# A change to a kernel

A Trainium2 kernel in Tile. Each change is traced through the code before it is run; then its result is given, and at the end why.

## The inputs

From the reference program:

~~~python
D_MODEL = 1024
BATCH = 1
SEQ = 2048
DEPTH = 2
CTX_LEN = 256
GRID_W = 64
ROPE_THETA = 10000.0
NORM_EPS = 1e-6
A_HEADS = 8
A_KV_HEADS = 2
A_HEAD_DIM = 64
A_WIDTH = A_HEADS * A_HEAD_DIM
WINDOW = 128
WBLK = 128
B_WIDTH = 512
CONV_W = 3
C_HEADS = 8
C_NOPE = 64
C_ROPE = 32
C_VDIM = 64
C_KV_LORA = 256
C_Q_LORA = 768
C_WIDTH = C_HEADS * C_VDIM
QBLK = 128
M_HEADS = 4
M_QK = 64
M_V = 128
M_WIDTH = M_HEADS * M_V
M_CHUNK = 64
E_GATE = A_WIDTH + B_WIDTH
O_GATE = C_WIDTH + M_WIDTH
E_COLS = (A_KV_HEADS * A_HEAD_DIM, A_KV_HEADS * A_HEAD_DIM,
          A_WIDTH,
          B_WIDTH, B_WIDTH, B_WIDTH,
          E_GATE)
E_CTX_COLS = sum(E_COLS[:2])
E_IN = sum(E_COLS)
O_COLS = (C_KV_LORA, C_ROPE,
          M_HEADS * M_QK, M_WIDTH, 4 * M_HEADS,
          C_Q_LORA,
          M_HEADS * M_QK, M_WIDTH,
          O_GATE)
O_CTX_COLS = sum(O_COLS[:5])
O_IN = sum(O_COLS)
N_EVEN = (DEPTH + 1) // 2
N_ODD = DEPTH // 2
_drawn_inputs = setup_inputs
def setup_inputs(seed: int = 0) -> dict:
    key = jax.random.key(seed)
    ks = jax.random.split(key, 24)
    nrm = lambda k, shape, s: jax.random.normal(k, shape, jnp.float32) * s
    d = D_MODEL
    return {
        'x': nrm(ks[0], (BATCH, SEQ, d), 1.0),
        'c': nrm(ks[1], (BATCH, d), 1.0),
        'ctx': nrm(ks[2], (BATCH, CTX_LEN, d), 1.0),
        'c_ctx': nrm(ks[3], (d,), 1.0),
        'mod_w': nrm(ks[4], (DEPTH, d, 3 * d), 0.5 * d ** -0.5),
        'mod_b': nrm(ks[5], (DEPTH, 3 * d), 0.02),
        'pre_norm_w': 1.0 + nrm(ks[6], (DEPTH, d), 0.05),
        'post_norm_w': 1.0 + nrm(ks[7], (DEPTH, d), 0.05),
        'e_w_in': nrm(ks[8], (N_EVEN, d, E_IN), d ** -0.5),
        'e_sink': nrm(ks[9], (N_EVEN, A_HEADS), 0.5),
        'e_conv_w': nrm(ks[10], (N_EVEN, CONV_W, B_WIDTH), CONV_W ** -0.5),
        'e_w_out': nrm(ks[11], (N_EVEN, E_GATE, d), E_GATE ** -0.5),
        'o_w_in': nrm(ks[12], (N_ODD, d, O_IN), d ** -0.5),
        'o_q_norm_w': 1.0 + nrm(ks[13], (N_ODD, C_Q_LORA), 0.05),
        'o_kv_norm_w': 1.0 + nrm(ks[14], (N_ODD, C_KV_LORA), 0.05),
        'o_w_uq': nrm(ks[15], (N_ODD, C_Q_LORA, C_HEADS * (C_NOPE + C_ROPE)), C_Q_LORA ** -0.5),
        'o_w_ukv': nrm(ks[16], (N_ODD, C_KV_LORA, C_HEADS * (C_NOPE + C_VDIM)), C_KV_LORA ** -0.5),
        'o_i_bias': nrm(ks[17], (N_ODD, 2, M_HEADS), 0.1),
        'o_f_bias': jnp.linspace(3.0, 6.0, M_HEADS, dtype=jnp.float32) + nrm(ks[18], (N_ODD, 2, M_HEADS), 0.1),
        'o_head_norm_w': 1.0 + nrm(ks[19], (N_ODD, M_WIDTH), 0.05),
        'o_w_out': nrm(ks[20], (N_ODD, O_GATE, d), O_GATE ** -0.5),
    }
def setup_inputs(seed=0):
    import zlib
    import numpy as np
    out = dict(_drawn_inputs(seed))
    spreads = {}
    factors = {'e_sink': 8.0,
     'o_q_norm_w': 8.0,
     'o_kv_norm_w': 8.0,
     'o_i_bias': 8.0,
     'o_head_norm_w': 4.669}
    for name, (base, spread) in spreads.items():
        noise = np.random.default_rng([zlib.crc32(name.encode()), seed]).standard_normal(out[name].shape)
        drawn = base * np.exp(spread * noise) if base else spread * noise
        out[name] = jnp.asarray(drawn.astype(out[name].dtype))
    for name, factor in factors.items():
        out[name] = (out[name] * factor).astype(out[name].dtype)
    return out
~~~

## The kernel

This version passes the check below. Parts that the changes do not touch are left out, as marked.

~~~python
from contextlib import ExitStack
import numpy as np
import concourse.bass as bass
import concourse.tile as tile
from concourse import mybir
from concourse.masks import make_identity
from concourse._compat import with_exitstack
F32 = mybir.dt.float32
F32R = mybir.dt.float32r
BF16 = mybir.dt.bfloat16
AF = mybir.ActivationFunctionType
ALU = mybir.AluOpType
AX = mybir.AxisListType
PSUM = bass.MemoryType.PSUM
NCTX, NLAT, D = 256, 2048, 1024
NTOK = NCTX + NLAT
NT = NTOK // 128
KD = D // 128
# ... lines 19 to 23 left out
def tile_hybrid(ctx: ExitStack, tc: tile.TileContext, I, out, dbg=None, stages=None, pre=None):
    nc = tc.nc
    V, A, G, T, S = nc.vector, nc.scalar, nc.gpsimd, nc.tensor, nc.sync
# ... lines 27 to 33 left out
    def mm(o, l, r, start, stop):
        T.matmul(o, l, r, start=start, stop=stop)
    def mm3(o, terms, start=True, stop=True):
        n = len(terms)
        for i, (lh, ll, rh, rl) in enumerate(terms):
            mm(o, lh, rh, start and i == 0, False)
            mm(o, lh, rl, False, False)
            mm(o, ll, rh, False, stop and i == n - 1)
    def transpose(o, src, idn):
        T.matmul(o, src, idn, is_transpose=True, start=True, stop=True)
    const = ctx.enter_context(tc.tile_pool(name="const", bufs=1))
# ... lines 45 to 49 left out
    sT = const.tile([128, KD, 2], F32, tag="sT", name="sT")
    A_col = [const.tile([128, KD, 2], F32, tag=f"A{l}", name=f"A{l}") for l in range(2)]
    B_col = [const.tile([128, KD, 2], F32, tag=f"B{l}", name=f"B{l}") for l in range(2)]
    g_col = [const.tile([128, KD, 2], F32, tag=f"g{l}", name=f"g{l}") for l in range(2)]
# ... lines 54 to 57 left out
    x1_d = scratch("x1_d", [NTOK, D])
# ... lines 59 to 61 left out
    zT_d = scratch("zT_d", [D, NLAT])
# ... lines 63 to 66 left out
    v_d = scratch("v_d", [8, 128, NT, 128])
    g1T_d = scratch("g1T_d", [D, NLAT])
    mgT_d = scratch("mgT_d", [16, NTOK])
    c_d = scratch("c_d", [128, 2, NT, 2, 130])
    rr_d = scratch("rr_d", [2, 4, NTOK])
    ap_d = scratch("ap_d", [2, 4, 3, NT])
    MODB, PRE, POST = 0, 24, 32
    CONVW, QN, KVN, HN = 80, 92, 98, 100
    def params():
        with tc.tile_pool(name="par", bufs=1) as sp, tc.tile_pool(name="par_ps", bufs=1, space=PSUM) as pp:
            rows = sp.tile([128, 128], F32, name="rows")
            cond = sp.tile([16, 128], F32, name="cond")
            A.dma_start(cond[:8], I["c"][0].rearrange("(r p) -> r p", p=128))
            A.dma_start(cond[8:], I["c_ctx"].rearrange("(r p) -> r p", p=128))
            srcs = []
            for l in range(2):
                srcs += [
                    (40 * l + MODB, 24, I["mod_b"][l].rearrange("(r p) -> r p", p=128)),
                    (40 * l + PRE, 8, I["pre_norm_w"][l].rearrange("(r p) -> r p", p=128)),
                    (40 * l + POST, 8, I["post_norm_w"][l].rearrange("(r p) -> r p", p=128)),
                ]
            srcs += [
                (CONVW, 12, I["e_conv_w"][0].rearrange("j (r p) -> (j r) p", p=128)),
                (QN, 6, I["o_q_norm_w"][0].rearrange("(r p) -> r p", p=128)),
                (KVN, 2, I["o_kv_norm_w"][0].rearrange("(r p) -> r p", p=128)),
                (HN, 4, I["o_head_norm_w"][0].rearrange("(r p) -> r p", p=128)),
            ]
            for i, (r, n, s) in enumerate(srcs):
                (A, G)[i % 2].dma_start(rows[r : r + n, :], s)
            ps = pp.tile([128, 16], F32, name="cond_t")
            transpose(ps, cond, ident[:16, :16])
            A.activation(sT, ps.rearrange("p (j k) -> p k j", j=2), AF.Silu)
# ... lines 99 to 128 stand in the diff
        wide = lambda ap: ap[:, :, None].to_broadcast([128, ap.shape[1], 2])
        if part == 2:
            V.tensor_add(g_col[l], mt, wide(mod[:, 16:24]))
            V.tensor_mul(g_col[l], g_col[l], wide(cols[:, 40 * l + POST : 40 * l + POST + 8]))
        else:
            o = 4 * part
            V.tensor_add(B_col[l][:, o : o + 4], mt[:, 0:4, :], wide(mod[:, o : o + 4]))
            a = A_col[l][:, o : o + 4]
            V.tensor_add(a, mt[:, 4:8, :], wide(mod[:, 8 + o : 12 + o]))
            V.scalar_tensor_tensor(a, a, 1.0, wide(cols[:, 40 * l + PRE + o : 40 * l + PRE + o + 4]),
                                   op0=ALU.add, op1=ALU.mult)
    def steps_of(gen, n):
        return [lambda: next(gen, None)] * n
    def drain(gen):
        for _ in gen:
            pass
    def merged(*lists):
        n = max(len(l) for l in lists)
        res = []
        for i in range(n):
            for l in lists:
                res += l[len(l) * i // n : len(l) * (i + 1) // n]
        return res
    def alongside(main, side, n):
        i = k = 0
        for _ in main:
            i += 1
            while k < len(side) and k < len(side) * i // n:
                side[k]()
                k += 1
        for f in side[k:]:
            f()
    def run_part(gen, n, side):
        k = 0
        for i in range(n):
            next(gen, None)
# ... lines 165 to 172 left out
    def hT_steps(l, tiles, hi, lo, t0, xsrc, xp, pp, halves=False, nx=4):
        st = {}
        def norm(a):
            def f():
                for t in tiles[a : a + 2]:
                    x = xp.tile([128, D], F32, tag="hx", name="hx", bufs=nx)
                    S.dma_start(x, xsrc(t))
                    jk = xp.tile([128, D], BF16, tag="hjk", name="hjk", bufs=1)
                    ms = xp.tile([128, 1], F32, tag="hms", name="hms", bufs=4)
                    A.activation(jk, x, AF.Square, accum_out=ms)
                    r = rstd_of(xp, ms, 1, 1.0 / D, "hr")
# ... lines 184 to 205 left out
        ns = [norm(a) for a in range(0, n, 2)]
        ts = [[tr(a, k) for k in range(0, KD, 2)] for a in range(0, n, 2)]
        if halves:
            return ns, [f for t in ts for f in t[:2]], [f for t in ts for f in t[2:]]
        res = ns[:2]
        for i, t in enumerate(ts):
            res += t
            if i + 2 < len(ns):
                res.append(ns[i + 2])
        return res
    def load_w(wsrc, pieces, wp, wmax=256):
        n = sum(p[1] for p in pieces)
        raw = wp.tile([128, KD, wmax], F32, tag="wraw", name="wraw")
        hi = wp.tile([128, KD, wmax], F32R, tag="whi", name="whi", bufs=2)
        lo = wp.tile([128, KD, wmax], F32R, tag="wlo", name="wlo", bufs=2)
        o = 0
        for c0, m in pieces:
            S.dma_start(raw[:, :, o : o + m], wsrc[:, c0 : c0 + m].rearrange("(k p) n -> p k n", p=128))
            o += m
        for k in range(0, KD, 4):
            A.activation(hi[:, k : k + 4, :n], raw[:, k : k + 4, :n], AF.Copy)
            (V if k else G).tensor_sub(lo[:, k : k + 4, :n], raw[:, k : k + 4, :n], f32(hi[:, k : k + 4, :n]))
        return hi, lo
    def rope(sp, dst, ps, cos, sin, hd, tag, width=0):
        _, a, h, _ = ps.shape
# ... lines 231 to 244 left out
    def xsrc0(t):
        return I["ctx"][0, t * 128 : (t + 1) * 128, :] if t < 2 else I["x"][0, (t - 2) * 128 : (t - 1) * 128, :]
    def layer0_in(be):
        with ExitStack() as es:
            hp = es.enter_context(tc.tile_pool(name="a_h", bufs=2, reuse_waits="tile"))
            wp = es.enter_context(tc.tile_pool(name="a_w", bufs=3, reuse_waits="tile"))
            xp = es.enter_context(tc.tile_pool(name="a_x", bufs=2, reuse_waits="tile"))
            op = es.enter_context(tc.tile_pool(name="a_o", bufs=2, reuse_waits="tile"))
            cp = es.enter_context(tc.tile_pool(name="a_c", bufs=1, reuse_waits="tile"))
            pp = es.enter_context(tc.tile_pool(name="a_ps", bufs=4, space=PSUM))
            cosA = cp.tile([128, 16, 32], F32, name="cosA")
            sinA = cp.tile([128, 16, 32], F32, name="sinA")
            A.dma_start(cosA, I["cosA"])
            A.dma_start(sinA, I["sinA"])
            ucar = cp.tile([128, 4, 2], F32, name="ucar")
            gcar = cp.tile([128, 4, 1], F32, name="gcar")
            w_in = I["e_w_in"][0]
            def new_h(p, i):
                return [p.tile([128, KD, NB * 128], F32R, tag=f"h{i}{j}", name=f"h{i}{j}", bufs=1) for j in range(2)]
            def block(b, hi, lo):
                t0 = b * NB
                segs = [(0, 256, 1), (256, 512, 258)] if b == 0 else [(0, 384, 2), (384, 384, 386)]
                def acc():
                    return pp.tile([128, 512], F32, tag="acc", name="acc")
                def fm(whi, wlo, m, n0, n, ks=range(KD), ps=None):
                    ps = ps or acc()
                    ms = slice(m * 128, (m + 1) * 128)
                    mm3(ps[:, :n], [(whi[:, k, ms], wlo[:, k, ms], hi[:, k, n0 : n0 + n], lo[:, k, n0 : n0 + n])
                                    for k in ks], ks[0] == 0, ks[-1] == KD - 1)
                    return ps[:, :n]
                def gate_a(f, early=False):
                    whi, wlo = load_w(w_in, [(2304 + f * 128, 256)], wp)
                    parts = [(m, n0, n) for m in range(2) for n0, n, _ in segs]
                    half = {}
                    if early:
                        for p in parts:
                            half[p] = acc()
                            fm(whi, wlo, *p, range(4), half[p])
                        yield
                    for m, n0, n in parts:
                        ps = fm(whi, wlo, m, n0, n, range(4, KD), half[m, n0, n]) if early else fm(whi, wlo, m, n0, n)
# ... lines 286 to 291 left out
                for wi, c0 in enumerate((0, 256, 512)):
                    whi, wlo = load_w(w_in, [(c0, 256)], wp)
                    for a in range(0, NB, 2):
                        ps = pp.tile([128, 2, 256], F32, tag="acc", name="acc")
                        for i in range(2):
                            sl = slice((a + i) * 128, (a + i + 1) * 128)
                            mm3(ps[:, i, :], [(hi[:, k, sl], lo[:, k, sl], whi[:, k, :], wlo[:, k, :]) for k in range(KD)])
# ... lines 299 to 312 left out
                for f in range(4):
# ... lines 314 to 324 left out
                            V.memset(u[:, 770:771], 0.0)
                    whi, wlo = load_w(w_in, [(1280 + f * 128, 128), (1792 + f * 128, 128)], wp)
                    for n0, n, p0 in segs:
                        A.activation(u[:, p0 : p0 + n], fm(whi, wlo, 0, n0, n), AF.Copy)
                        yield
                    for n0, n, p0 in segs:
                        V.tensor_mul(u[:, p0 : p0 + n], u[:, p0 : p0 + n], fm(whi, wlo, 1, n0, n))
                        yield
                    whi, wlo = load_w(w_in, [(2304 + 512 + f * 128, 128), (768 + f * 128, 128)], wp)
                    for n0, n, p0 in segs:
                        A.activation(gg[:, p0 - 1 : p0 - 1 + n], fm(whi, wlo, 0, n0, n), AF.Silu)
                        yield
                    for n0, n, p0 in segs:
                        V.tensor_mul(gg[:, p0 - 1 : p0 - 1 + n], gg[:, p0 - 1 : p0 - 1 + n], fm(whi, wlo, 1, n0, n))
                        yield
                    no = 769 if b == 2 else 768
                    cw = [cols[:, CONVW + 4 * j + f : CONVW + 4 * j + f + 1] for j in range(3)]
                    V.tensor_scalar_mul(cv[:, :no], u[:, 0:no], cw[0])
                    V.scalar_tensor_tensor(cv[:, :no], u[:, 1 : no + 1], cw[1], cv[:, :no], op0=ALU.mult, op1=ALU.add)
                    V.scalar_tensor_tensor(cv[:, :no], u[:, 2 : no + 2], cw[2], cv[:, :no], op0=ALU.mult, op1=ALU.add)
                    G.tensor_mul(cv[:, :no], cv[:, :no], gg[:, :no])
                    fs = slice(f * 128, (f + 1) * 128)
                    if b == 0:
                        V.tensor_copy(ucar[:, f, :], u[:, 768:770])
                        V.tensor_copy(gcar[:, f, :], gg[:, 768:769])
                        G.dma_start(gb_d[fs, 0:256], cv[:, 0:256])
                        G.dma_start(gb_d[fs, 256 : 256 + 511], cv[:, 257:768])
                    else:
                        V.tensor_copy(ucar[:, f, :], u[:, 768:770])
                        V.tensor_copy(gcar[:, f, :], gg[:, 768:769])
                        G.dma_start(gb_d[fs, t0 * 128 - 1 : t0 * 128 - 1 + no], cv[:, :no])
                for f in range(0 if b else 2, 4, 2):
# ... lines 357 to 381 stand in the diff
        def step(j, k):
            def f():
                ps = pp.tile([128, 512], F32, tag=tag, name="gps", bufs=2)
                for i in range(4):
                    mm(ps[:, i * 128 : (i + 1) * 128], g_col[l][:, k + i, j : j + 1].to_broadcast([128, 128]), ident, True, True)
                A.activation(res[j][:, k * 128 : (k + 4) * 128], ps, AF.Copy)
            return f
        return res, [step(j, k) for j in js for k in (0, 4)]
    def load_wout(wsrc, sp, new_raw, ks):
        hi = {k: sp.tile([128, D], F32R, name=f"wohi{k}") for k in ks}
        lo = {k: sp.tile([128, D], F32R, name=f"wolo{k}") for k in ks}
        def step(k):
            def f():
                raw = new_raw()
                S.dma_start(raw, wsrc[k * 128 : (k + 1) * 128, :])
                A.activation(hi[k], raw, AF.Copy)
                G.tensor_sub(lo[k], raw, f32(hi[k]))
            return f
        return (hi, lo), [step(k) for k in ks]
    def out_proj(gh, gl, wo, grow, xs, dst, sp, pp, nb=1):
        st = {}
        def step(n, k0):
            def f():
                cs = slice(n * 512, (n + 1) * 512)
                if k0 == 0:
                    if n == 0:
                        st["y"] = sp.tile([128, D], F32, tag="y", name="y", bufs=nb)
                        st["ms"] = sp.tile([128, 2], F32, tag="yms", name="yms", bufs=2)
                        st["xr"] = sp.tile([128, D], F32, tag="xr", name="xr", bufs=nb)
                        S.dma_start(st["xr"], xs)
                    st[n] = pp.tile([128, 512], F32, tag="Y", name="Y", bufs=nb)
                ps, y, ms = st[n], st["y"], st["ms"]
                for k in range(k0, k0 + 2):
                    mm(ps, gh[:, k, :], wo[0][k][:, cs], k == 0, False)
                    mm(ps, gh[:, k, :], wo[1][k][:, cs], False, False)
                    mm(ps, gl[:, k, :], wo[0][k][:, cs], False, k == KD - 1)
                if k0 + 2 < KD:
# ... lines 419 to 426 left out
                r = rstd_of(sp, m1, 1, 1.0 / D, "yr")
                for c in (slice(0, 512), slice(512, D)):
# ... lines 429 to 432 left out
        return [step(n, k) for n in range(2) for k in range(0, KD, 2)]
    def attn_setup(be, xp, ps):
        kp = be.enter_context(tc.tile_pool(name="b_k", bufs=1, side="right", reuse_waits="tile"))
# ... lines 436 to 446 left out
        S.dma_start(sink, I["e_sink"][0][None].to_broadcast([128, 8]))
# ... lines 448 to 451 left out
        part = kp.tile([128, 8], BF16, name="part")
        for i in range(3):
            V.tensor_copy(part, sink)
            V.tensor_copy(sink3[32 * i : 32 * i + 1, :], part[32 * i : 32 * i + 1, :])
            if i < 2:
                V.tensor_sub(sink, sink, part)
# ... lines 458 to 485 left out
        def raw():
            return xp.tile([128, D], F32, tag="hx", name="bx", bufs=6)
        def tps(a):
            return ps.tile([128, 512], F32, tag="tp", name="btp", bufs=2)[:, : a * 128].rearrange("p (a n) -> p a n", a=a)
        def kv_step(t):
            def f():
                x = raw()
# ... lines 493 to 495 left out
        wo, wo_steps = load_wout(I["e_w_out"][0], kp, raw, range(1))
        steps = [kv_step(t) for t in range(2 + RING)] + [lambda: prep_q(2, raw()[:, :512], qs0, tps(4))] + g_steps + wo_steps
        return steps, (idb, msk, ones, sink3, (Kc, Kr, Vc, Vr), qs0, prep_kv, prep_q, grow, wo)
    RING = 6
    def layer0_attn(held):
        with ExitStack() as es:
            tl = dict(reuse_waits="tile")
            sp = es.enter_context(tc.tile_pool(name="b_s", bufs=2, **tl))
            wp = es.enter_context(tc.tile_pool(name="b_w", bufs=1, **tl))
            yp = es.enter_context(tc.tile_pool(name="b_y", bufs=2, **tl))
            pp = es.enter_context(tc.tile_pool(name="b_ps", bufs=2, space=PSUM, **tl))
            idb, msk, ones, sink3, (Kc, Kr, Vc, Vr), qs0, fill_kv, fill_q, grow, wo = held
            def prep_kv(t):
                fill_kv(t, sp.tile([128, 256], F32, tag="kv", name="kv"), sp.tile([128, 2, 2, 64], F32, tag="kk", name="kk"),
                        pp.tile([128, 2, 128], F32, tag="T", name="Tk"))
            def prep_q(t):
                qs = sp.tile([128, 2, 4, 128], F32R, tag="qs", name="qs")
                fill_q(t, sp.tile([128, 512], F32, tag="q", name="q"), qs, pp.tile([128, 4, 128], F32, tag="T", name="Tq"))
# ... lines 514 to 519 left out
            def score(t, g, hh, qs, Ps):
# ... lines 521 to 524 left out
                s = pp.tile([128, 1024], F32, tag="S", name="S", bufs=2)
                mm(s[:, 255:256], ones, sink3[:, h : h + 1], True, True)
                mm(s[:, 256:512], qh, Kc[:, g, 0, :], True, False)
                mm(s[:, 256:512], qh, Kc[:, g, 1, :], False, True)
                if t >= 2:
# ... lines 530 to 536 left out
                    for j, r, n in runs:
# ... lines 538 to 543 left out
                        for i, op in enumerate(ops):
                            mm(*op, i == 0, i == len(ops) - 1)
# ... lines 546 to 554 left out
            def pv_steps(t, g, Ps, at):
                kts = keys(t)[0]
                st = {}
                def tr(j):
                    def f():
                        if j == 0:
                            st["O"] = pp.tile([128, 4, 128], F32, tag="O", name="O", bufs=1)
                        tp = pp.tile([128, 512], F32, tag="T", name="Tp")
# ... lines 563 to 571 left out
                def pv(j):
# ... lines 573 to 575 left out
                    mm(of, v, st[j][0], j == 0, False)
                    mm(of, v, st[j][1], False, j == len(kts) - 1)
                def last():
                    O = st["O"]
                    for j in range(max(0, len(kts) - 2), len(kts)):
                        pv(j)
                    ol = sp.tile([64, 4, 128], F32, tag="ol", name="ol", bufs=1)
                    A.activation(ol, O[64:128], AF.Copy)
                    for e in range(2):
                        V.tensor_add(at[64 * e : 64 * e + 64, 2 * g : 2 * g + 2, :], O[0:64, e::2, :], ol[:, e::2, :])
                return [tr(j) for j in range(len(kts))] + [last]
            def gate(t, at):
                gh = yp.tile([128, KD, 128], F32R, tag="gh", name="gh")
                gl = yp.tile([128, KD, 128], F32R, tag="gl", name="gl")
                gb = sp.tile([128, 4, 128], F32, tag="gb", name="gb")
                S.dma_start(gb, gb_d[:, t * 128 : (t + 1) * 128].rearrange("(f p) n -> p f n", p=128))
                za = sp.tile([128, 4, 128], F32, tag="za", name="za", bufs=1)
                S.dma_start(za, za_d[:, t * 128 : (t + 1) * 128].rearrange("(f p) n -> p f n", p=128))
                split(gh[:, 4:, :], gl[:, 4:, :], gb)
                V.tensor_mul(at, at, za)
                return gh, gl
            def gate2(gg, at):
                split(gg[0][:, :4, :], gg[1][:, :4, :], at)
            more, wo_steps = load_wout(I["e_w_out"][0], wp, lambda: yp.tile([128, D], F32, tag="woraw", name="woraw", bufs=2),
                                       range(1, KD))
            for i in range(2):
                wo[i].update(more[i])
            seq = list(range(2, 10)) + [0, 1] + list(range(10, NT))
            prepared = set(range(2 + RING))
            def need(i):
                r = []
                for kt in keys(seq[i])[0] if i < NT else []:
                    if kt not in prepared:
                        prepared.add(kt)
                        r.append(lambda kt=kt: prep_kv(kt))
                return r
# ... lines 612 to 618 stand in the diff
                    Ps = {}
                    main = [lambda hh=hh, qs=qs, Ps=Ps, g=g, t=t: score(t, g, hh, qs, Ps) for hh in range(4)]
                    side = list(pv_q)
                    if g == 0:
# ... lines 623 to 629 stand in the diff
                            gg = gate(seq[n - 1], at_prev)
                            extra.append(lambda gg=gg, a=at_prev: gate2(gg, a))
                        if n + 1 < NT:
                            def nq(t=seq[n + 1]):
# ... lines 634 to 640 stand in the diff
                at_prev = at
                if n + 1 < NT:
                    qs = nonlocal_q[0]
            merge(pv_q, op_steps(seq[NT - 2], gg))
            gg = gate(seq[NT - 1], at_prev)
            gate2(gg, at_prev)
            for f in op_steps(seq[NT - 1], gg):
                f()
    def layer1_in(ue):
        with ExitStack() as es:
            tl = dict(reuse_waits="tile")
            xp = es.enter_context(tc.tile_pool(name="c_x", bufs=2, **tl))
            hp = es.enter_context(tc.tile_pool(name="c_h", bufs=1, **tl))
            op = es.enter_context(tc.tile_pool(name="c_o", bufs=4, **tl))
            wes = ExitStack()
            wp = [wes.enter_context(tc.tile_pool(name="c_w", bufs=3, **tl))]
            pp = es.enter_context(tc.tile_pool(name="c_ps", bufs=4, space=PSUM, **tl))
            right = dict(bufs=1, side="right", **tl)
            hp1 = tc.tile_pool(name="c_h1", **right)
            w_in = I["o_w_in"][0]
            WM = 264
            def new_h(p, i):
                return [p.tile([128, KD, NB * 128], F32R, tag=f"h{i}{j}", name=f"h{i}{j}", bufs=1) for j in range(2)]
            def xsrc1(t):
                return x1_d[t * 128 : (t + 1) * 128, :]
            def block(b, hi, lo):
                t0 = b * NB
                chunks = [(c, min(WM, 1840 - c)) for c in range(0, 1840, WM)] + [(2096, 256), (2352, 256)]
                for c0, n in chunks:
                    whi, wlo = load_w(w_in, [(c0, n)], wp[0], WM)
                    for a in range(NB):
                        t = t0 + a
                        m = min(n, 1072 - c0) if t < 2 else n
                        if m <= 0:
                            continue
                        ps = pp.tile([128, 512], F32, tag="acc", name="acc")
                        sl = slice(a * 128, (a + 1) * 128)
                        mm3(ps[:, :m], [(hi[:, k, sl], lo[:, k, sl], whi[:, k, :m], wlo[:, k, :m]) for k in range(KD)])
                        o = op.tile([128, WM], F32, tag="o", name="o")
                        ts = slice(t * 128, (t + 1) * 128)
                        if c0 < 1840:
                            V.tensor_copy(o[:, :m], ps[:, :m])
                            S.dma_start(p1_d[ts, c0 : c0 + m], o[:, :m])
                        else:
                            A.activation(o[:, :m], ps[:, :m], AF.Sigmoid)
                            S.dma_start(mo_d[(t - 2) * 128 : (t - 1) * 128, c0 - 2096 : c0 - 2096 + m], o[:, :m])
                        yield
                segs = [(256, 512)] if b == 0 else [(0, 384), (384, 384)]
                wn, wm = (256, WM) if b < 2 else (128, 128)
                for c0 in list(range(1840, 2096, wn)) + list(range(2608, 3632, wn)):
                    whi, wlo = load_w(w_in, [(c0, wn)], wp[0], wm)
                    for m in range(wn // 128):
                        for n0, n in segs:
                            ps = pp.tile([128, 512], F32, tag="acc", name="acc")
                            ms = slice(m * 128, (m + 1) * 128)
                            mm3(ps[:, :n], [(whi[:, k, ms], wlo[:, k, ms], hi[:, k, n0 : n0 + n], lo[:, k, n0 : n0 + n])
                                            for k in range(KD)])
                            o = op.tile([128, 512], F32, tag="oz", name="oz", bufs=2)
                            l0 = t0 * 128 + n0 - NCTX
                            if c0 < 2096:
                                A.activation(o[:, :n], ps[:, :n], AF.Copy)
                                r = c0 - 1840 + m * 128
                                S.dma_start(mqT_d[r : r + 128, l0 : l0 + n], o[:, :n])
                            else:
                                A.activation(o[:, :n], ps[:, :n], AF.Silu)
                                r = c0 - 2608 + m * 128
                                S.dma_start(zT_d[r : r + 128, l0 : l0 + n], o[:, :n])
                            yield
            def hT(b, h):
                return hT_steps(1, list(range(b * NB, (b + 1) * NB)), *h, b * NB, xsrc1, xp, pp)
            with hp1 as q:
                h0, h1 = new_h(hp, 0), new_h(q, 1)
                for f in hT(0, h0):
                    f()
                alongside(block(0, *h0), hT(1, h1), 54)
                h2 = new_h(hp, 0)
                alongside(block(1, *h1), hT(2, h2), 70)
            last = block(2, *h2)
            with tc.tile_pool(name="u_kv", **right) as q:
                run_part(last, 54, [lambda: None] * 4 + kv_steps(q, xp, pp))
            wes.close()
            wp[0] = es.enter_context(tc.tile_pool(name="c_w2", bufs=2, **tl))
            uw = ue.enter_context(tc.tile_pool(name="u_w", **right))
            uc = ue.enter_context(tc.tile_pool(name="u_q", **right))
            early, *us = uq_steps(uw, xp, uc)
            with tc.tile_pool(name="u_g", **right) as q:
                run_part(last, 20, merged([lambda: None] * 2 + steps_of(gates(q, pp), 24), [lambda: None] * 4 + early))
            drain(last)
        return us
    def split(hi, lo, src, eng=None):
        A.activation(hi, src, AF.Copy)
        (eng or G).tensor_sub(lo, src, f32(hi))
    def merge(*lists):
        for f in merged(*lists):
            f()
    def kv_steps(wp, xp, pp):
        cosC = wp.tile([128, 16, 16], F32, name="cosC")
        sinC = wp.tile([128, 16, 16], F32, name="sinC")
        S.dma_start(cosC, I["cosC"])
        S.dma_start(sinC, I["sinC"])
        ukv = {}
        for k in range(2):
            raw = xp.tile([128, D], F32, tag="hx", name="ukvraw", bufs=4).rearrange("p (h d) -> p h d", d=128)
            S.dma_start(raw, I["o_w_ukv"][0][k * 128 : (k + 1) * 128, :].rearrange("p (h d) -> p h d", d=128))
            for nm, o in (("k", 0), ("v", 64)):
                hi = wp.tile([128, 8, 64], F32R, name=f"ukv{nm}h{k}")
                lo = wp.tile([128, 8, 64], F32R, name=f"ukv{nm}l{k}")
                split(hi, lo, raw[:, :, o : o + 64])
                ukv[nm, k] = (hi.rearrange("p h d -> p (h d)"), lo.rearrange("p h d -> p (h d)"))
        st = {}
        def norm(t):
            def f():
                x = st[t] = xp.tile([128, D], F32, tag="hx", name="kvx", bufs=4)
# ... lines 754 to 758 left out
                if t >= 2:
                    four = lambda ap: ap.rearrange("p (a h d) -> p a h d", a=1, h=1)
                    rope(wp, four(x[:, 800:832]), four(x[:, 256:288]),
                         cosC[:, t - 2 : t - 1, :], sinC[:, t - 2 : t - 1, :], 16, "rk")
            return f
        def tr(t):
            def f():
                x = st[t]
                if t % 2 == 0:
                    st["n", t] = (wp.tile([128, 2, 256], F32R, tag="ckh", name="ckh", bufs=2),
                                  wp.tile([128, 2, 256], F32R, tag="ckl", name="ckl", bufs=2),
                                  wp.tile([32, 2, 256], F32R, tag="kro", name="kro", bufs=2))
# ... lines 771 to 785 left out
        def val(t):
            def f():
                hi, lo, _ = st["n", t - t % 2]
# ... lines 789 to 792 left out
                vo = wp.tile([128, 8, 128], F32R, tag="vo", name="vo", bufs=2)
# ... lines 794 to 796 left out
        def key(t, a):
            def f():
                hi, lo, _ = st["n", t]
                o = wp.tile([128, 2, 2, 256], F32R, tag="kn", name="kn", bufs=2)
# ... lines 801 to 808 left out
        ns = [norm(t) for t in range(NT)]
        res = ns[:2]
        late = []
        for t in range(0, NT, 2):
            res += ns[t + 2 : t + 4] + [tr(t), tr(t + 1)] + late
            late = [val(t), val(t + 1), key(t, 0), key(t, 2)]
        return res + late
    def uq_steps(wp, xp, cp):
        cosC = wp.tile([128, 16, 16], F32, name="cosC")
        sinC = wp.tile([128, 16, 16], F32, name="sinC")
        S.dma_start(cosC, I["cosC"])
        S.dma_start(sinC, I["sinC"])
        uq = {}
        early = []
        def weights(k):
            raw = xp.tile([128, D], F32, tag="hx", name="uqraw", bufs=4)[:, :768]
            for nm, n in (("n", 64), ("r", 32)):
                hi = wp.tile([128, 8, n], F32R, name=f"uq{nm}h{k}")
                lo = wp.tile([128, 8, n], F32R, name=f"uq{nm}l{k}")
                uq[nm, k] = (hi.rearrange("p h d -> p (h d)"), lo.rearrange("p h d -> p (h d)"))
            def ld():
                S.dma_start(raw, I["o_w_uq"][0][k * 128 : (k + 1) * 128, :])
            def f():
                r = raw.rearrange("p (h d) -> p h d", d=96)
# ... lines 833 to 857 left out
        def tr(t, a):
            def f():
# ... lines 860 to 863 left out
                hi, lo, _ = st["n", t - t % 2]
                sl = slice(t % 2 * 128, t % 2 * 128 + 128)
                tp = pp.tile([128, 512], F32, tag="T", name="tp", bufs=2)[:, :384].rearrange("p (k n) -> p k n", k=3)
# ... lines 867 to 872 left out
        def rot(t):
            def f():
                hi, lo, _ = st["n", t - t % 2]
# ... lines 876 to 881 left out
        def rot_T(t):
            def f():
                qro = st["n", t - t % 2][2]
                sl = slice(t % 2 * 128, t % 2 * 128 + 128)
                tp = pp.tile([128, 512], F32, tag="T", name="tpr", bufs=2)[:, :256].rearrange("p (k n) -> p k n", k=2)
# ... lines 887 to 896 left out
        def nope(t, a):
            def f():
                hi, lo, _ = st["n", t]
# ... lines 900 to 911 left out
        pp = sp = None
# ... lines 913 to 917 left out
        for t in range(0, 16, 2):
# ... lines 919 to 926 left out
            elif t == 2:
                res += late[:2] + ahead + merged(first, late[2:3]) + late[3:] + last
            else:
                res += merged(first, late[:3]) + late[3:] + last
# ... lines 931 to 946 left out
    def mla(pps, pp, hd_a, ha, sc, states, first):
        with ExitStack() as es:
            tl = dict(reuse_waits="tile")
            sp = es.enter_context(tc.tile_pool(name="d_s", bufs=2, side="right", **tl))
# ... lines 951 to 953 left out
            def score_steps(hd, qg):
                (kh, kl), (qh, ql), _ = hd
                st = {"P": {}}
                def chunk(j, i):
                    def f():
# ... lines 959 to 962 left out
                        ps = pp.tile([128, CW], F32, tag="S", name="S", bufs=2)
                        for c, n in ((0, 512), (512, 256)):
                            ks = slice(i * CW + c, i * CW + c + n)
                            mm(ps[:, c : c + n], qh[:, sl], kh[:, ks], True, False)
                            mm(ps[:, c : c + n], qh[:, sl], kl[:, ks], False, False)
                            mm(ps[:, c : c + n], ql[:, sl], kh[:, ks], False, True)
# ... lines 969 to 990 left out
            def pv_steps(hd, h, qg, sc):
                VH = hd[2]
                st = {}
                def step(kt):
                    def f():
                        if kt == 0:
                            st["O"] = pp.tile([128, 512], F32, tag="O", name="O", bufs=2)
                        tp = pp.tile([128, 512], F32, tag="T", name="T", bufs=2)
# ... lines 999 to 1020 left out
                def pv(kt):
                    ph, pl = st[kt]
                    mm(st["O"], VH[:, kt, :], ph, kt == 0, False)
                    mm(st["O"], VH[:, kt, :], pl, False, kt == NT - 1)
# ... lines 1025 to 1030 left out
            for h in range(8):
                if 0 < h < 7:
                    nxt, ld = load_head(h + 1, hps[(h + 1) % 2])
                for qg in range(4):
                    chunks, fin, st = score_steps(hd, qg)
                    new = pv_steps(hd, h, qg, st)
                    for i, c in enumerate(chunks):
# ... lines 1038 to 1052 left out
                        ns = 3 if h == qg == 0 else 1
                        for f in states[:ns]:
                            f()
                        states = states[ns:]
                    carry = new
                    if h == 0 and qg == 2:
# ... lines 1059 to 1062 left out
                        hps[1] = es.enter_context(tc.tile_pool(name="d_b", bufs=1, side="right", **tl))
                        nxt, ld = load_head(1, hps[1])
                    if h == 7 and qg == 0:
                        hd_a.close()
                        kp = ctx.enter_context(tc.tile_pool(name="e_k", bufs=1, **tl))
                        wo, pre = load_wout(I["o_w_out"][0], kp, lambda: kp.tile([128, D], F32, tag="woraw", name="woraw", bufs=2), range(4))
# ... lines 1069 to 1075 left out
    mg = ctx.enter_context(tc.tile_pool(name="mg", bufs=1))
    gcol = mg.tile([128, 4, 2, NT, 4], F32, name="gcol")
    aprev = mg.tile([128, 2, 2, NT], F32, name="aprev")
    def gates(rp, pp):
# ... lines 1080 to 1084 left out
        S.dma_start(bias[:, 0], I["o_i_bias"][0][None].to_broadcast([128, 2, 4]))
        S.dma_start(bias[:, 1], I["o_f_bias"][0][None].to_broadcast([128, 2, 4]))
# ... lines 1087 to 1097 left out
        mt = rp.tile(cs, F32, name="gmt")
# ... lines 1099 to 1114 left out
        for d in range(2):
            bp = pp.tile([128, NT * 4], F32, tag="kacc", name="gbp", bufs=2)
            mm(bp, tri[:, d, :], lf[:, d].rearrange("p t h -> p (t h)"), True, True)
# ... lines 1118 to 1123 left out
        def to_rows(dst, src, t0):
            n = min(4, NT - t0)
            tp = pp.tile([R, 512], F32, tag="kacc", name="gt", bufs=2)
            for i in range(n):
                transpose(tp[:, i * 128 : (i + 1) * 128], src[:, t0 + i, :], ident)
# ... lines 1129 to 1158 left out
        for a in range(0, NT, 9):
# ... lines 1160 to 1162 left out
            for d in range(2):
                V.tensor_copy(mt[:, d, a : a + 9, :], tp[:, :, 32 * d : 32 * d + 4])
# ... lines 1165 to 1167 left out
        V.tensor_sub(bt, bt, mt)
# ... lines 1169 to 1177 left out
        A.activation(fl, mt, AF.Exp, scale=-1.0)
# ... lines 1179 to 1194 left out
    def state_steps(cp, sp, pp):
# ... lines 1196 to 1204 left out
        def state(t):
            def f():
# ... lines 1207 to 1211 left out
                for pr in range(2):
                    ps = pp.tile([128, 2, 130], F32, tag="O", name="cps", bufs=2)
                    for d in range(2):
                        for e in range(2):
                            h = 2 * pr + e
                            mm(ps[64 * e : 64 * e + 64, d, :], kw[:, d, h, :], v[:, h, :], True, True)
# ... lines 1218 to 1238 left out
    def out_tile(t, sp, pp, hw, gs):
# ... lines 1240 to 1251 left out
        tp = pp.tile([128, 2, 128], F32, tag="T", name="ktp", bufs=1)
# ... lines 1253 to 1265 left out
        for e in range(2):
            st = pp.tile([128, 2, 128], F32, tag="S", name="st", bufs=1)
            for pr in range(2):
                es_ = slice(64 * e, 64 * e + 64)
                mm(st[:, pr, :], kT[es_, pr, :], q[es_, pr, :], True, True)
# ... lines 1271 to 1274 left out
        for h in range(4):
# ... lines 1276 to 1279 left out
            mm(pa, q[es_, h // 2, :], C[es_, h // 2, :, :], True, True)
# ... lines 1281 to 1283 left out
            for d in range(2):
                mm(pb[:, d, :], Dm[:, d, h, :], v[:, h, :], True, True)
# ... lines 1286 to 1308 left out
        tp = pp.tile([128, 4, 128], F32, tag="T", name="otp", bufs=1)
# ... lines 1310 to 1314 left out
    def up(ue, pools, us):
        tl = dict(reuse_waits="tile")
        pps, hd_a, sc = ExitStack(), ExitStack(), ExitStack()
        pp = pps.enter_context(tc.tile_pool(name="ud_ps", bufs=2, space=PSUM, **tl))
        ha = hd_a.enter_context(tc.tile_pool(name="d_a", bufs=1, **tl))
        ms = sc.enter_context(tc.tile_pool(name="m_s", bufs=2, **tl))
        mc = sc.enter_context(tc.tile_pool(name="m_c", bufs=1, **tl))
        st = state_steps(mc, ms, pp)
        pools(ue.enter_context(tc.tile_pool(name="u_s", bufs=2, side="right", **tl)), pp)
# ... lines 1324 to 1335 left out
    def layer1_out(wo, grow):
        with ExitStack() as es:
            tl = dict(reuse_waits="tile")
            sp = es.enter_context(tc.tile_pool(name="e_s", bufs=2, **tl))
            kp = es.enter_context(tc.tile_pool(name="e_k2", bufs=1, **tl))
            mp = es.enter_context(tc.tile_pool(name="e_m", bufs=2, **tl))
            pp = es.enter_context(tc.tile_pool(name="e_ps", bufs=2, space=PSUM, **tl))
            hw = kp.tile([128, 512], F32, name="hw")
            S.dma_start(hw, I["o_head_norm_w"][0][None].to_broadcast([128, 512]))
            wo2, ld = load_wout(I["o_w_out"][0], kp, lambda: sp.tile([128, D], F32, tag="woraw", name="woraw", bufs=2), range(4, KD))
# ... lines 1346 to 1348 left out
            def mixed(t):
                gs[t] = [sp.tile([128, KD, 128], F32R, tag=f"g{i}", name=f"g{i}", bufs=3) for i in range(2)]
                yield from out_tile(t + 2, mp, pp, hw, gs[t])
# ... lines 1352 to 1362 left out
            merge(flat(0, N), ld)
            for t in range(16):
# ... lines 1365 to 1367 left out
                merge(o, flat(N + LAG * t, N + LAG * (t + 1)))
# ... lines 1369 to 1387 left out
_INS = ["x", "c", "ctx", "c_ctx", "mod_w", "mod_b", "pre_norm_w", "post_norm_w", "e_w_in", "e_sink", "e_conv_w",
        "e_w_out", "o_w_in", "o_q_norm_w", "o_kv_norm_w", "o_w_uq", "o_w_ukv", "o_i_bias", "o_f_bias",
        "o_head_norm_w", "o_w_out"]
def _rope_tables(rot):
    row = np.repeat(np.arange(32), 64).astype(np.float32)
# ... lines 1393 to 1395 left out
    ang = np.concatenate([row[:, None] * inv, col[:, None] * inv], axis=-1)
    lay = lambda a: np.ascontiguousarray(a.astype(np.float32).reshape(16, 128, -1).transpose(1, 0, 2))
    return lay(np.cos(ang)), lay(np.sin(ang))
def kernel(**inputs):
# ... lines 1400 to 1409 left out
    out = nc.dram_tensor("out_0_dram", (1, NLAT, D), F32, kind="ExternalOutput").ap()
# ... lines 1411 to 1414 left out
~~~

## The check

Each version is built for the chip and then run in the instruction-level simulator with its race detector on. The run must end, and the outputs must be finite and agree with the reference within bounds. A version can fail by a data race, a semaphore race, a deadlock, NaN or inf, wrong values, a read of memory that it has not written, or a refusal by the build. The simulator fills memory that was never written with NaN and refuses most reads of bytes that still belong to an earlier tile. Tile gives a tile its slot at its first write; tiles of one tag take their slots in the order in which the code first writes them, while other ready work may be reordered; a deadlock over slots is found when the kernel is built. The race detector takes semaphore waits and drains, with what follows from them, as order. Queue order serves between TensorE's matmuls and transposes, except in the row-tile case below; on another engine it does not order a compute instruction's write after an earlier compute instruction's read, whatever the distance. It also counts as data races, when nothing orders them, two engines on one PSUM bank and 32-partition quadrant, reads included; two matmuls from different row tiles of one tiling mode into one bank and quadrant; and two Pool instructions in which different Q7 cores both read or both write the same 16 partitions, the cores being counted from each operand's start partition. A wait on an engine's compute instruction covers its earlier compute instructions. Most reads of SBUF or PSUM bytes last written under another tensor's name are refused, padding included.

## Change 1, to the kernel above

~~~diff
--- before.py
+++ after.py
@@ -99,30 +99,28 @@
             ps = pp.tile([128, 104], F32, name="par_t")
             transpose(ps, rows[:104, :], ident[:104, :104])
             A.activation(cols, ps, AF.Copy)
-    def modulation(l, part, sp, tag, mp):
-        acc = mp.tile([128, 512], F32, tag="macc", name=f"macc{l}{part}", bufs=1)
-        for k in range(0, KD, 2):
-            w = sp.tile([128, 2048], F32, tag=tag, name=f"mw{l}{part}_{k}")
-            w = w.rearrange("p (k r n) -> p k r n", k=2, r=2)
-            for i in range(2):
-                src = I["mod_w"][l, (k + i) * 128 : (k + i + 1) * 128, :]
-                if part == 2:
-                    src = src[:, 2048:].rearrange("p (r n) -> p r n", r=2)
-                else:
-                    src = src[:, :2048].rearrange("p (r h n) -> p r h n", r=2, h=2)[:, :, part, :]
-                S.dma_start(w[:, i], src)
-            for i in range(2):
-                for r in range(2):
-                    o = 64 * i + 32 * r
-                    mm(acc[o : o + 2, :], sT[:, k + i, :], w[:, i, r], k == 0, k == KD - 2)
+    def modulation(l, part, new, acc_ps, mt_ps):
+        for k in range(KD):
+            if k == 0:
+                acc = acc_ps()
+            w = new().rearrange("p (r n) -> p r n", r=2)
+            src = I["mod_w"][l, k * 128 : (k + 1) * 128, :]
+            if part == 2:
+                src = src[:, 2048:].rearrange("p (r n) -> p r n", r=2)
+            else:
+                src = src[:, :2048].rearrange("p (r h n) -> p r h n", r=2, h=2)[:, :, part, :]
+            S.dma_start(w, src)
+            for r in range(2):
+                o = 64 * (k % 2) + 32 * r
+                mm(acc[o : o + 2, :], sT[:, k, :], w[:, r], k < 2, k >= KD - 2)
             yield
-        row = sp.tile([2, 2, 512], F32, tag=tag, name=f"mrow{l}{part}")
+        row = new()[:2].rearrange("p (r n) -> p r n", r=2)
         for r in range(2):
             V.tensor_copy(row[:, r, :], acc[32 * r : 32 * r + 2, :])
         for r in range(2):
             V.tensor_add(row[:, r, :], row[:, r, :], acc[64 + 32 * r : 66 + 32 * r, :])
         yield
-        mt = mp.tile([128, 8, 2], F32, tag="mtr", name=f"mtr{l}{part}", bufs=1)
+        mt = mt_ps()[:, :16].rearrange("p (c j) -> p c j", j=2)
         for ch in range(8):
             transpose(mt[:, ch, :], row[:, ch // 4, (ch % 4) * 128 : (ch % 4 + 1) * 128], ident[:2, :2])
         mod = cols[:, 40 * l + MODB : 40 * l + MODB + 24]
@@ -357,25 +355,29 @@
                     yield from gate_a(f)
             def hT(b, h, **kw):
                 return hT_steps(0, list(range(b * NB, (b + 1) * NB)), *h, b * NB, xsrc0, xp, pp, nx=6, **kw)
-            def mods(l, parts, p=wp):
-                return [f for i in parts for f in steps_of(modulation(l, i, p, "wraw", pp), 6)]
+            def mods(l, i, new=lambda: wp.tile([128, 2 * D], F32, tag="wraw", name="mw")[:, :D]):
+                return steps_of(modulation(
+                    l, i, new,
+                    lambda: pp.tile([128, 512], F32, tag="macc", name="macc", bufs=1),
+                    lambda: pp.tile([128, 16], F32, tag="mtr", name="mtr", bufs=1)), 10)
             h0 = new_h(hp, 0)
             ns, low, high = hT(0, h0, halves=True)
             gen = block(0, *h0)
-            with tc.tile_pool(name="a_m", bufs=6, reuse_waits="tile") as mp:
-                merge(mods(0, [0], mp), ns)
+            with tc.tile_pool(name="a_m", bufs=12, reuse_waits="tile") as mp:
+                new = lambda: mp.tile([128, D], F32, tag="mw", name="mw")
+                merge(mods(0, 0, new), ns)
                 for f in low:
                     f()
                 next(gen)
-                for f in mods(0, [1], mp) + high:
+                for f in mods(0, 1, new) + high:
                     f()
             with tc.tile_pool(name="a_h1", bufs=1, side="right", reuse_waits="tile") as q:
                 h1 = new_h(q, 1)
-                alongside(gen, merged(hT(1, h1), mods(0, [2])), 49)
+                alongside(gen, merged(hT(1, h1), mods(0, 2)), 49)
                 h2 = new_h(hp, 0)
-                alongside(block(1, *h1), merged(hT(2, h2), mods(1, [0, 1])), 49)
+                alongside(block(1, *h1), hT(2, h2), 49)
             prep, res = attn_setup(be, xp, pp)
-            alongside(block(2, *h2), mods(1, [2]) + [lambda: None] * 4 + prep, 49)
+            alongside(block(2, *h2), merged(mods(1, 2), [lambda: None] * 4 + prep), 49)
         return res
     def gate_rows(l, sp, pp, js, tag="T"):
         res = {j: sp.tile([128, D], F32, tag=f"grow{j}", name=f"grow{j}", bufs=1) for j in js}
@@ -612,7 +614,11 @@
             def op_steps(t, gg):
                 return out_proj(*gg, wo, grow[1 if t < 2 else 0], xsrc0(t), x1_d[t * 128 : (t + 1) * 128, :], yp, pp)
             qs = qs0
-            pv_q, op_q = [], wo_steps
+            raw = lambda: yp.tile([128, D], F32, tag="woraw", name="bmw", bufs=2)
+            md_q = [f for i in range(2) for f in steps_of(modulation(
+                1, i, raw, lambda: pp.tile([128, 512], F32, tag="Y", name="macc", bufs=1),
+                lambda: pp.tile([128, 512], F32, tag="T", name="mtr")), 10)]
+            pv_q, op_q = [], merged(wo_steps, md_q)
             for n, t in enumerate(seq):
                 at = sp.tile([128, 4, 128], F32, tag="at", name="at")
                 for g in range(2):
@@ -623,7 +629,7 @@
                         if n > 1:
                             op_q += op_steps(seq[n - 2], gg)
                         extra = need(n + 1)
-                        k = 2 if n < 2 else len(op_q) // 2
+                        k = (len(op_q) + 3) // (4 - 2 * n) if n < 2 else len(op_q) // 2
                     else:
                         extra = []
                         if n > 0:
@@ -634,7 +640,7 @@
                                 nonlocal_q.append(prep_q(t))
                             nonlocal_q = []
                             extra.insert(0, nq)
-                        k = 2 if n < 2 else len(op_q)
+                        k = len(op_q) // 3 if n < 1 else len(op_q)
                     merge(main, side, op_q[:k], extra)
                     op_q = op_q[k:]
                     pv_q = pv_steps(t, g, Ps, at)
~~~

### Trace

1. Hunks in order.
 - `modulation`: takes three factories. One [128,1024] weight tile per k, `acc` is made at k == 0, and the row tile comes from `new()`.
 - `mods`: one part per call, 10 steps, tags `wraw`, `macc`, `mtr`. Pool `a_m` goes from 6 to 12 buffers.
 - Schedule: layer 1 parts 0 and 1 leave block 1. Part 2 of layer 1 is merged with `prep`.
 - `layer0_attn`: `md_q` is added, using tags `woraw` (bufs=2), `Y` (bufs=1) and `T` (2). It is merged with `wo_steps`.
 - The two `k =` lines get new quotas for `op_q`.

2. Do 10 steps finish the generator? The k loop yields 8 times (k = 0..7). The yield after the row adds is the 9th, and the 10th `next` runs the transposes and the tail. `steps_of(..., 10)` is therefore exact, and every part writes its column tile.

3. Accumulation flags. At k=0, o=0 and 32 with start true (`k < 2`). At k=1, o=64 and 96, start true. At k=3, o=64 and 96, both flags false. At k=6, o=0 and 32 stop; at k=7, o=64 and 96 stop. The Trainium skill's PSUM page puts the bits of a `first_mm` matmul per bank and 32-partition quadrant, so the start at k=1 in quadrants 2 and 3 leaves the sums in quadrants 0 and 1 alone. Each quadrant gets one start, on its first matmul. All four contract over 128 partitions, so row tiles do not differ. The output is [2,512] fp32, one bank.

4. Shapes. `new()` gives [128,1024], rearranged to [128,2,512]. For part 2, `src[:, 2048:]` is [128,2,512]. For parts 0 and 1, `(r h n)` with h indexed by `part` is [128,2,512]. DMA, tile and moving operand `w[:, r]` of 512 agree. The row is `new()[:2]` as [2,2,512]: both r halves are copied, then added to, and the transposes read only partitions 0 and 1. Nothing unwritten is read. `mt_ps()[:, :16]` becomes [128,8,2], and the eight transposes write all 16 columns before the adds read them. The transposes are fp32, so each pair of columns lands at its own address.

5. Operand rules on the row adds: `V.tensor_add(row, row, acc[64 + 32 * r ...])` has one SBUF and one PSUM input, and only one from PSUM. That keeps both the one-PSUM-input rule and the rule for two SBUF inputs in different quadrants.

6. `a_m` space: 12 x 4096 = 49152 bytes, against 6 x 8192 = 49152 before. The `wraw` tile is [128,2048] fp32, 8192 bytes, the same as `load_w`'s raw of 8 x 256. No growth.

7. Order in the prologue. `merge(mods(0, 0, new), ns)` finishes part 0, columns 0..3, before `low`. `low` is `t[:2]`, whose k values are 0 and 2. `next(gen)` then multiplies `range(4)`. `mods(0, 1, new)` precedes `high`. The columns needed are written first.

8. Could a held row starve `wraw`? The row is written at step 9 and last read at step 10, and between them `load_w` may take a slot. With three slots, the row in one and raw in another, the transposes need no later `wraw` tile. The row's release depends only on earlier work, so no cycle forms.

9. Block 2: `merged(mods(1, 2), [lambda: None] * 4 + prep)` starts `prep` earlier. What does it read? `kv_step(t)` covers t < 2 + 6 = 8 and `prep_q` takes tile 2. Block 0 starts at `t0 = 0`, and `segs` covers 768 tokens, so NB = 6. Blocks 0 and 1 cover tiles 0..11, all issued before block 2. Gate rows for layer 0 need `g_col[0]`, finished inside block 0's `alongside`, which runs all leftovers. Tags of `prep` (`hx`, `tp`) are apart from `wraw`, `macc` and `mtr`. PSUM in this pool: acc 4, macc 1, mtr 1, tp 2, which makes 8 banks.

10. Quotas in attention. `wo_steps` is 7 (k = 1..7) and `md_q` is 20, so 27. n=0, g=0: 30 // 4 = 7, leaving 20. n=0, g=1: 20 // 3 = 6, leaving 14. n=1, g=0: 17 // 2 = 8, leaving 6. n=1, g=1: all. At n=2 `op_q` is empty before `op_steps` is added, so every `wo` tile is written in program order before `out_proj` reads it.

11. Tag `Y`, one slot. The first modulation holds it from its step 1 to its step 9; the second takes it at its own step 1, after the row copies. `out_proj` first writes `Y` at n=2 or later. There is no nesting, so no circular wait. Banks: S is 2 x 2, T 2, O 1, Y 1, which is 8, unchanged.

12. Tag `T`: can `mtr` be trapped between `Tp` tiles? Its transposes and adds are in one step, depending on the row written a step before. The `Tp` factory call is also inside a step. Copies out of either need no later `T` tile. The row-group change (K=2 after K=128) in one bank happens only on slot reuse. That waits for the previous tile's readers, hence its matmuls.

13. Tag `woraw`, two slots, shared by weight loads, modulation weights and rows. Take a row in slot 0 and a wo raw in slot 1 between steps 9 and 10. The wo raw is released by `A.activation` and `G.tensor_sub`, the row by PE transposes that wait for V and for their `T` slot (step 12). A later DMA waits for the transposes; these follow V, which waited for the slot's former readers. Partitions 2..127 are thus ordered too. A DMA's full-tile write precedes each weight read, so no bytes of an older name are read.

14. Late binding: `modulation(1, i, raw, ...)` binds `i` when the generator is made, and the lambdas use only pools. `acc` is local to each generator. Layer 1's `A_col` and `B_col` are complete by n=1, well before `layer1_in`, and `g_col[1]` by the end of block 2. The left-out lines of `attn_setup` hide its exact PSUM tags, and nothing printed points against them.

15. Weighing: no fault was found. The riskiest access is `acc` in the single `Y` bank with rows in `woraw`. The line `k = len(op_q) // 3 if n < 1 else len(op_q)` closes it, emptying the queue before `out_proj` claims `Y`. The forecast is that the version passes, with a small remainder for slot scheduling at the build.

Verdict before the run: it passes the check (chance of passing: 88 in 100).

### Result

The version passed the check.

## Why change 1 passed

A near version was refused by the build:

~~~text
ValueError: Not enough space for pool "a_m" with 44 kb per partition, max_allocated=0 in MemoryType.SB. There was 36.59375 kb per partition left
  Pool allocated at kernel.py:366
  line 1417, in kernel: tile_hybrid(tc, aps, out)
~~~

From that version to this one:

~~~diff
--- before.py
+++ after.py
@@ -356,7 +356,7 @@
             def hT(b, h, **kw):
                 return hT_steps(0, list(range(b * NB, (b + 1) * NB)), *h, b * NB, xsrc0, xp, pp, nx=6, **kw)
-            def mods(l, i, p=wp, bufs=3):
+            def mods(l, i, new=lambda: wp.tile([128, 2 * D], F32, tag="wraw", name="mw")[:, :D]):
                 return steps_of(modulation(
-                    l, i, lambda: p.tile([128, D], F32, tag="mw", name="mw", bufs=bufs),
+                    l, i, new,
                     lambda: pp.tile([128, 512], F32, tag="macc", name="macc", bufs=1),
                     lambda: pp.tile([128, 16], F32, tag="mtr", name="mtr", bufs=1)), 10)
@@ -364,10 +364,11 @@
             ns, low, high = hT(0, h0, halves=True)
             gen = block(0, *h0)
-            with tc.tile_pool(name="a_m", bufs=1, reuse_waits="tile") as mp:
-                merge(mods(0, 0, mp, 11), ns)
+            with tc.tile_pool(name="a_m", bufs=12, reuse_waits="tile") as mp:
+                new = lambda: mp.tile([128, D], F32, tag="mw", name="mw")
+                merge(mods(0, 0, new), ns)
                 for f in low:
                     f()
                 next(gen)
-                for f in mods(0, 1, mp, 11) + high:
+                for f in mods(0, 1, new) + high:
                     f()
             with tc.tile_pool(name="a_h1", bufs=1, side="right", reuse_waits="tile") as q:
~~~

The tightest place is SBUF when `a_m` opens. `bufs=12` tiles of [128,1024] fp32 take 12 x 4096 = 49152 bytes, 48 KiB.

The default factory `wp.tile([128, 2 * D], F32, tag="wraw", name="mw")[:, :D]` keeps this legal. Its 8192-byte tile has the size of `load_w`'s `raw`, KD x 256 x 4, so tag `wraw` grows by nothing and `wp` gains no slots.

The near version gave `wp` a tag of its own, `tag="mw"` with `bufs=3`: 3 x 4096 bytes, 12 KiB more. Its message says that `a_m` wanted 44 KiB, which is 11 x 4 KiB, and that 36.59375 KiB were left. Without the extra tag 48.59375 KiB are left, if the pools in place are otherwise the same, as the printed difference suggests. So 48 KiB fit with about 0.59 KiB to spare, which the pass agrees with.

The rule comes from the code and the message: tiles of one tag share its `bufs` slots, and a pool must fit in what remains. The old kernel's 6 tiles of 8192 bytes also made 48 KiB.

The flags `k < 2` and `k >= KD - 2` give each of the four quadrants one start, as the PSUM page of the Trainium skill requires.

On a chip. No chip run of this version is shown, and a pass in the simulator leaves that open.

The trace in hindsight. The forecast was right. Step 6 decided it: 12 x 4096 equals 6 x 8192, and `wraw` keeps its 8192 bytes. Step 15 nevertheless named the `Y` bank and `woraw` as the riskiest access, while the near version's run points to SBUF space, where about 0.59 KiB remained.



The counts in steps 2, 3 and 10 recount the same: 10 steps per part, one start per quadrant, and quotas 7, 6, 8, 6 over 27 entries. Step 9 took the bank total without the left-out transpose lines of `hT_steps`, and step 14 noted the hidden PSUM tags of `attn_setup`. The pass settles both for build and simulator, and also the remaining doubt about slot scheduling at the build.

To carry over. When a change gives temporary tiles a different size or tag, add up each pool that is open at the same time: a new tag adds its own `bufs` slots, while a tile of equal size under an existing tag adds none.
